# A change to a kernel

A Trainium2 kernel in Tile. Each change is traced through the code before it is run; then its result is given, and at the end why.

## The inputs

From the reference program:

~~~python
D_MODEL = 1024
BATCH = 1
SEQ = 256
DEPTH = 1
CHUNK = 64
Q_BLOCK = 128
POOL_WINDOWS = (2, 4, 8, 16)
N_POOL_GROUPS = len(POOL_WINDOWS)
POOL_GROUP_DIM = D_MODEL // 8
POOL_DIM = N_POOL_GROUPS * POOL_GROUP_DIM
N_HEADS = 8
HEAD_DIM = D_MODEL // 16
V_HEAD_DIM = 2 * HEAD_DIM
QK_DIM = N_HEADS * 2 * HEAD_DIM
V_DIM = N_HEADS * V_HEAD_DIM
IN_DIM = POOL_DIM + 2 * QK_DIM + V_DIM
D_FF = 4 * D_MODEL
N_BRANCHES = 2
EPS = 1e-6
GRID_W = 64
CTX_LEN = 256
MLA_HEADS = 8
MLA_NOPE = 64
MLA_ROPE = 32
MLA_QK = MLA_NOPE + MLA_ROPE
MLA_V = 64
Q_LORA = 384
KV_LORA = 256
NA_HEADS = 8
NA_DIM = 64
NA_WIN_H = 8
NA_WIN_W = 16
MIX_WIDTH = MLA_HEADS * MLA_V + NA_HEADS * NA_DIM
Q_COLS = Q_LORA + NA_HEADS * NA_DIM
KV_COLS = KV_LORA + MLA_ROPE + 2 * NA_HEADS * NA_DIM
N_GROUPS = 4
EXPERTS_PER_GROUP = 4
N_EXPERTS = N_GROUPS * EXPERTS_PER_GROUP
TOP_K_IN_GROUP = 2
D_EXPERT = 512
ROPE_THETA = 10000.0
NORM_EPS = 1e-6
MASK_VALUE = -1e30
_drawn_inputs = setup_inputs
def setup_inputs(seed=0):
    out = dict(first_inputs(seed))
    for name, value in second_inputs(seed + 1).items():
        if name != "x":
            out[name + "_2"] = value
    return out
def setup_inputs(seed=0):
    import zlib
    import numpy as np
    out = dict(_drawn_inputs(seed))
    spreads = {}
    factors = {'b_gate': 8.0,
     'ctx_2': 3.628,
     'b_mod_2': 5.407,
     'norm_attn_g_2': 8.0,
     'norm_ffn_g_2': 8.0,
     'q_a_norm_g_2': 8.0,
     'kv_a_norm_g_2': 8.0,
     'w_uq_2': 4.327,
     'na_rel_bias_2': 8.0,
     'b_router_group_2': 8.0,
     'b_router_expert_2': 31.8,
     'final_norm_g_2': 9.056}
    for name, (base, spread) in spreads.items():
        noise = np.random.default_rng([zlib.crc32(name.encode()), seed]).standard_normal(out[name].shape)
        drawn = base * np.exp(spread * noise) if base else spread * noise
        out[name] = __import__('jax').numpy.asarray(drawn.astype(out[name].dtype))
    for name, factor in factors.items():
        out[name] = (out[name] * factor).astype(out[name].dtype)
    return out
~~~

## The kernel

This version passes the check below. Parts that the changes do not touch are left out, as marked.

~~~python
import numpy as np
from contextlib import ExitStack, contextmanager
import concourse.bass as bass
import concourse.tile as tile
from concourse import bacc, mybir
from concourse._compat import with_exitstack
from concourse.bass_utils import run_bass_kernel_spmd
from concourse.masks import make_identity
F32 = mybir.dt.float32
F32R = mybir.dt.float32r
I32 = mybir.dt.int32
AF = mybir.ActivationFunctionType
OP = mybir.AluOpType
AX = mybir.AxisListType
PSUM = bass.MemoryType.PSUM
D = 1024
T = 256
H = 8
EPS = 1e-6
NEG = -1e30
LAMBDA_INIT = 0.2
SLOPES = [2.0 ** (-8.0 * (i + 1) / 8) for i in range(8)]
C_GMIX, C_BGATE, C_PSCALE, C_GFFN, C_GQ, C_GK, C_GSUB = 0, 8, 24, 28, 36, 37, 38
C_GATT, C_QA, C_KVA, C_C, C_CC = 39, 47, 50, 52, 60
C_BSH, C_BSC = 68, 76
NCOL = 84
FAR = 4096.0
CAP = 128.0
AHEAD_LOAD = 0
LAT_SFREE = 4.0
LAT_SQ = 2.2
LAT_RSTD = 4.5
LAT_K = 4.5
LAT_POOL = 4.5
LAT_NORM = 6.0
LAT_SM = 9.0
LAT_SPLIT = 3.0
# ... lines 38 to 43 left out
AHEAD_SPLIT = 300
CHAIN = 300
MM = 0.328
MODP = 0
MIXP = 1000
HEADP = 300
PREK = 1
XDVE = 4
WARM = 30
X1P = 300
ACC2 = (0, 1, 5, 7)
TPB = ((4, 5), (4, 5), (4, 4), (4, 3))
MODW = 512
NAVB = 0
ROUTE = 3000
FINP = 250
TLD = 16
XLD = 4
HID = 2
WARM2 = 0
SEQ = 1
LGM = 4
BESIDE = ("a0", "h0", "l0", "a1", "h1", "reduce", "summed", "l1", "newton", "group", "a2", "held")
XGS = ((0, 6), (1, 3))
OST = ("sq", None)
EARLY = (None, 0, 3)
HALF = 0
QDUP = 1
MS2 = 3
MS3 = 5
NAVP = 300
SCN = ()
SCM = ()
MODS = {9: 10, 10: 11, 11: 10}
MODQ = ((8,), (9,), (10,), (11,))
MODG = ((12,), (13,), (14,), (15,), (), (), (), ())
MODM = ((), (), (), ())
MODO = ((), (), (), ())
GUP = 0
ROT = (7, 12, 9, 4, 5, 8, None, None, None, None)
FFN_MOD = dict(enumerate(((0,), (1,), (16,), (2,), (3,), (17,), (4,), (5,), (18,), (6,), (7,), (19,), (20,), (21,), (22,), (23,))))
class Jobs:
    def __init__(self):
        self.clock = 0.0
        self.jobs = []
    def add(self, rank, gen):
        self.jobs.append([rank, self.clock, None, gen])
# ... lines 91 to 106 left out
def tile_two_blocks(ctx, tc, a, dbg=None, upto=99):
    nc = tc.nc
    consts = ctx.enter_context(tc.tile_pool(name="consts", bufs=1))
    act = ctx.enter_context(tc.tile_pool(name="act", bufs=1))
    wraw = ctx.enter_context(tc.tile_pool(name="wraw", bufs=4))
    whl = ctx.enter_context(tc.tile_pool(name="whl", bufs=4))
    wk = ctx.enter_context(tc.tile_pool(name="wk", bufs=2))
    dram = ctx.enter_context(tc.tile_pool(name="dram", bufs=1, space=bass.MemoryType.DRAM))
    pp = ctx.enter_context(tc.tile_pool(name="pp", bufs=1, space=PSUM))
    def big(slot, shape, dt, name):
        return act.tile(shape, dt, name=name, tag=f"B{slot}")
    def bank(i, name, dt=F32):
        return pp.tile([128, 512], dt, name=name, tag=f"P{i}")
    mm_i = [0]
    mm_banks = [(0, 1, 2)]
    def mmbank(name):
        b = mm_banks[0]
        mm_i[0] += 1
        return bank(b[mm_i[0] % len(b)], name)
    def dump(name, ap):
        if dbg is not None and name in dbg:
            nc.sync.dma_start(dbg[name], ap.bitcast(F32) if ap.dtype == F32R else ap)
    table = {"load": None, "uses": []}
    def order(later, earlier):
        tc.add_manual_dep(later, earlier.name, mybir.DependencyInfo(mybir.DependencyClass.NoSync,
                                                                    mybir.DependencyReason.DATA), reason="table order")
    def lut(*args, **kw):
        i = nc.scalar.activation(*args, **kw).ins
        if table["load"] is not None:
            order(i, table["load"])
        table["uses"].append(i)
        return i
    def use_table(name):
        i = nc.scalar.preload_act_table_set(name).ins
        for u in table["uses"]:
            order(i, u)
        table["load"] = i
        table["uses"] = []
    matmul, transpose = nc.tensor.matmul, nc.tensor.transpose
    def load(ap, shape=(128, 2048), slot=None):
        if slot is None:
            w = wraw.tile(list(shape), F32, name="w", tag="w")
        else:
            w = big(slot, list(shape), F32, "w")
        with tc.high_priority(offset=AHEAD_LOAD):
            nc.sync.dma_start(w, ap)
        return w
    early = []
    def split(src, n, after=None):
        hi = whl.tile([128, 1024], F32R, name="whi", tag="whi")[:, :n]
        lo = whl.tile([128, 1024], F32R, name="wlo", tag="wlo")[:, :n]
        with tc.high_priority(offset=AHEAD_SPLIT):
            i = nc.scalar.copy(hi, src).ins, nc.vector.tensor_sub(lo, src, hi).ins
            early[:] = [*early, *i][-4:]
        if after is not None:
            for n in range(2):
                order(i[n], after[n])
        return hi, lo
    def split_block(w, after=None, start=0):
        parts = [split(w[:, i * 1024:(i + 1) * 1024], 1024, after if i >= start else None) for i in range(2)]
        def at(idx, width):
            o = idx * width
            g, r = divmod(o, 1024)
            return parts[g][0][:, r:r + width], parts[g][1][:, r:r + width]
        return at
    def mm3(out, w, x, start, stop):
        i = matmul(out, w[0], x[0], start=start, stop=False).ins
        matmul(out, w[0], x[1], start=False, stop=False)
        matmul(out, w[1], x[0], start=False, stop=stop)
        return i
    def dense_pair(wsrc, xs, name, kt=8, pb=None, raw=None):
        w = split_block(load(wsrc) if raw is None else raw)
        ps = (pb or mmbank(name))
        for m in range(2):
            for k in range(kt):
                hi, lo = w(k, 256)
                mm3(ps[:, m * 256:(m + 1) * 256], (hi[:, m * 128:(m + 1) * 128], lo[:, m * 128:(m + 1) * 128]),
                    (xs[0][:, k, :], xs[1][:, k, :]), k == 0, k == kt - 1)
        return ps
    def dense_steps(ps, w, xs, groups=(range(8),), width=256):
# ... lines 187 to 201 left out
    cols = consts.tile([128, NCOL], F32, name="cols")
    nc.sync.dma_start(cols, a["cols"])
    cs = consts.tile([128, 16], F32, name="cs")
    lut(cs, cols[:, C_C:C_C + 16], AF.Silu)
    xT = big(0, [128, 8, T], F32, "xT")
    first = wraw.tile([128, 2048], F32, name="w", tag="w")
# ... lines 208 to 213 left out
    meanD = consts.tile([128, 1], F32, name="meanD")
    nc.gpsimd.memset(meanD, 1.0 / 1024)
    mean256 = consts.tile([128, 1], F32, name="mean256")
    nc.gpsimd.memset(mean256, 1.0 / 256)
    mean384 = consts.tile([128, 1], F32, name="mean384")
    nc.gpsimd.memset(mean384, 1.0 / 384)
    onesf = wk.tile([128, 128], F32, name="onesf", tag="nt", bufs=1)
    nc.gpsimd.memset(onesf, 1.0)
    ones_r = consts.tile([128, 128], F32R, name="ones_r")
    nc.vector.tensor_copy(ones_r, onesf)
    ones = ones_r.bitcast(F32)
    mean64 = consts.tile([128, 2], F32, name="mean64")
    nc.gpsimd.memset(mean64, 0.0)
    nc.gpsimd.memset(mean64[0:64, 0:1], 1.0 / 64)
    nc.gpsimd.memset(mean64[64:128, 1:2], 1.0 / 64)
    ident = consts.tile([128, 128], F32, name="ident")
    make_identity(nc, ident)
    warm = bank(7, "warm")
    for _ in range(WARM):
        nc.tensor.matmul(warm[:, 0:128], ones_r, ones_r, start=True, stop=True)
    dist = consts.tile([128, 384], F32, name="dist", tag="cA")
    pfix = consts.tile([128, 4, 16], F32, name="pfix", tag="cC")
    lam4 = consts.tile([128, 4], F32, name="lam4")
    neglam = lam4[:, 3:4]
    gq8 = consts.tile([128, 2], F32, name="gq8")
    def col(i, n=1):
        return cols[:, i:i + n]
    def small_inputs():
        nc.sync.dma_start(pfix, a["pfix"])
        nc.sync.dma_start(dist, a["dist"])
        lq = wk.tile([128, 256], F32, name="lq", tag="nt", bufs=1)
        nc.sync.dma_start(lq, a["lambda_qk"].to_broadcast([128, 256]))
        lscr = wk.tile([128, 64], F32, name="lscr", tag="am")
        nc.vector.tensor_tensor_reduce(out=lscr, in0=lq[:, 0:64], in1=lq[:, 64:128], scale=1.0, scalar=0.0,
# ... lines 248 to 250 left out
        lame = consts.tile([128, 2], F32, name="lame")
        lut(lame, lam4[:, 0:2], AF.Exp)
        nc.vector.tensor_sub(lam4[:, 2:3], lame[:, 1:2], lame[:, 0:1])
        nc.vector.tensor_scalar(lam4[:, 3:4], lam4[:, 2:3], -LAMBDA_INIT, None, op0=OP.add)
        nc.vector.tensor_scalar(gq8[:, 0:1], col(C_GQ), 0.125, None, op0=OP.mult)
        nc.vector.tensor_scalar(gq8[:, 1:2], col(C_GSUB), 1.0 - LAMBDA_INIT, None, op0=OP.mult)
    def scaled_split(hi, lo, src, gain):
        nc.scalar.activation(hi, src, AF.Copy, scale=gain)
        nc.vector.scalar_tensor_tensor(lo, src, gain, hi, op0=OP.mult, op1=OP.subtract)
    def copy_split(hi, lo, src):
        nc.scalar.copy(hi, src)
        nc.vector.tensor_sub(lo, src, hi)
    def small(n, name, bufs=2):
        return wk.tile([128, n], F32, name=name, tag=name, bufs=bufs)
    def rstd(out, v, n):
        y = small(16, "ry")[:, :n]
        t = small(16, "rt")[:, :n]
        lut(y, v, AF.Ln)
        e = lut(y, y, AF.Exp, scale=-0.5)
        nc.vector.tensor_mul(t, y, y)
        nc.vector.scalar_tensor_tensor(t, v, -0.5, t, op0=OP.mult, op1=OP.mult)
        nc.vector.scalar_tensor_tensor(out, t, 1.5, y, op0=OP.add, op1=OP.mult)
        return e
    def rstd_dve(out, v, n):
        y = small(4, "dy")[:, :n]
        t = small(4, "dt")[:, :n]
        nc.vector.tensor_scalar(y.bitcast(I32), v.bitcast(I32), 1, None, op0=OP.logical_shift_right)
        nc.vector.tensor_scalar(y.bitcast(I32), y.bitcast(I32), -1, 0x5f3759df, op0=OP.mult, op1=OP.add)
        for i in range(3):
            nc.vector.tensor_mul(t, y, y)
            nc.vector.scalar_tensor_tensor(t, v, -0.5, t, op0=OP.mult, op1=OP.mult)
            nc.vector.scalar_tensor_tensor(out if i == 2 else y, t, 1.5, y, op0=OP.add, op1=OP.mult)
    def squares(src):
        acc = None
        for p in range(4):
            sq = wk.tile([128, 2, T], F32, name="sq", tag="sq")
            nc.scalar.activation(sq, src[:, 2 * p:2 * p + 2, :], AF.Square)
            if acc is None:
                acc = wk.tile([128, T], F32, name="sqa", tag="ny")
                nc.vector.tensor_add(acc, sq[:, 0, :], sq[:, 1, :])
            else:
                nc.vector.tensor_add(sq[:, 0, :], sq[:, 0, :], sq[:, 1, :])
                nc.vector.tensor_add(acc, acc, sq[:, 0, :])
        return acc
    def mean_mm(ps, acc):
        for tb in range(2):
            matmul(ps[:, tb:tb + 1], acc[:, tb * 128:(tb + 1) * 128], meanD, start=True, stop=True)
    def rows_of_cols(ps, c):
        for tb in range(2):
            matmul(ps[:, tb * 128:(tb + 1) * 128], c[:, tb:tb + 1].to_broadcast([128, 128]), ident,
                             start=True, stop=True)
    macc = {}
    MOD_SLOT = {0: 5, 1: 6, 4: 7, 5: 8}
    @contextmanager
    def low_priority(n):
        p = tc.cur_priority
        tc.cur_priority = p + n
        yield
        tc.cur_priority = p + (tc.cur_priority - p - n)
    def mod_block(i, slot=None):
        j, kk = divmod(i, 4)
        w = load(a["w_mod"][i], slot=slot)
        if kk == 0:
            macc[j] = (slot12[:, 0:D] if j == 2 else slot12[:, 1536:2560] if j == 3 else
                       big(MOD_SLOT[j], [128, 2, D] if j < 2 else [128, D], F32, "macc"))
            if j >= 2:
                nc.gpsimd.memset(macc[j], 0.0)
                nc.sync.dma_start(macc[j][0:1, :], a["b_mod"][j:j + 1, :])
        accs = [macc[j][:, 0], macc[j][:, 1]] if j < 2 else [macc[j]]
        with low_priority(MODP):
            for k2 in range(2):
                for n, acc in enumerate(accs):
                    c = cs[:, n * 8 + kk * 2 + k2:n * 8 + kk * 2 + k2 + 1]
                    for o in range(0, D, MODW):
                        m = acc[:, o:o + MODW]
                        src = w[:, k2 * D + o:k2 * D + o + MODW]
                        if j < 2 and kk == 0 and k2 == 0:
                            nc.vector.tensor_scalar(m, src, c, None, op0=OP.mult)
                        else:
                            nc.vector.scalar_tensor_tensor(m, src, c, m, op0=OP.mult, op1=OP.add)
    def mod_sums(j):
        if j < 4:
            accs = [macc[j][:, 0], macc[j][:, 1]] if j < 2 else [macc[j]]
            ps = bank(7, "mod")
            for n in range(len(accs)):
                for m in range(8):
                    matmul(ps[:, n * 8 + m:n * 8 + m + 1], accs[n][:, m * 128:(m + 1) * 128], ones[:, 0:1],
                           start=True, stop=True)
            if j >= 2:
                nc.vector.tensor_copy({2: g1col, 3: sh2col}[j], ps[:, 0:8])
            else:
                p2 = ps[:, 0:16].rearrange("p (n m) -> p n m", n=2)
                d = mcol[:, j::2, :]
                nc.vector.tensor_add(d, p2, col(C_BSH + 8 * j, 8).unsqueeze(1).to_broadcast([128, 2, 8]))
                if j == 1:
                    nc.vector.scalar_tensor_tensor(d, d, 1.0, col(C_GATT, 8).unsqueeze(1).to_broadcast([128, 2, 8]),
                                                   op0=OP.add, op1=OP.mult)
            return
        parts = []
        for hf in range(2):
            f = slice(hf * 512, hf * 512 + 512)
            hi = wk.tile([128, 512], F32R, name="mhi", tag="ah")
            lo = wk.tile([128, 512], F32R, name="mlo", tag="al")
            copy_split(hi, lo, macc[j][:, f])
            parts.append((hi, lo))
        yield
        for hf in range(2):
            f = slice(hf * 512, hf * 512 + 512)
            ps = bank(7, "mod")
            matmul(ps, ones_r, parts[hf][0], start=True, stop=False)
            matmul(ps, ones_r, parts[hf][1], start=False, stop=True)
            if j == 4:
                nc.vector.scalar_tensor_tensor(a2row[:, f], ps, 1.0, a2row[:, f], op0=OP.add, op1=OP.mult)
            else:
                nc.scalar.copy(g2row[:, f], ps)
        yield
        if j == 4:
            ps = bank(7, "modc")
            for m in range(8):
                transpose(ps[:, m:m + 1], a2row[0:1, m * 128:(m + 1) * 128], ident[0:1, 0:1])
            nc.vector.tensor_copy(a2col, ps[:, 0:8])
    xh = big(1, [128, 8, T], F32R, "xh")
    xl = big(2, [128, 8, T], F32R, "xl")
    for k in range(8):
        if k < XDVE:
            g = col(C_GMIX + k)
            nc.vector.tensor_scalar(xh[:, k, :], xT[:, k, :], g, None, op0=OP.mult)
            nc.vector.scalar_tensor_tensor(xl[:, k, :], xT[:, k, :], g, xh[:, k, :], op0=OP.mult, op1=OP.subtract)
        else:
            scaled_split(xh[:, k, :], xl[:, k, :], xT[:, k, :], col(C_GMIX + k))
    xs = (xh, xl)
    slot12 = big(12, [128, 2560], F32, "macc")
    kxb = slot12[:, 1024:1536]
    mse = consts.tile([128, 2], F32, name="mse")
    epsq = consts.tile([128, 2], F32, name="epsq")
    rcol = consts.tile([128, 2], F32, name="rcol")
    rb = consts.tile([128, T], F32, name="rb", tag="cB")
# ... lines 388 to 397 left out
    J = Jobs()
    done = set()
    ups = []
    def when(*names):
        return lambda: all(n in done for n in names)
    def stats():
# ... lines 404 to 417 left out
        for b in range(2):
            nc.vector.tensor_mul(upad[:, 2 * b:2 * b + 2, 16:], ups[b].rearrange("p (m t) -> p m t", m=2),
                                 rb.unsqueeze(1).to_broadcast([128, 2, T]))
        wg = big(11, [128, 2, 512], F32R, "wg")
        wgh, wgl = wg[:, 0], wg[:, 1]
# ... lines 423 to 427 left out
    def pool_group(g, wgh, wgl):
# ... lines 429 to 431 left out
        while sh < w:
            nxt = wk.tile([128, 16 + T], F32, name="win", tag="sb0")
# ... lines 434 to 438 left out
        mixed = wk.tile([128, T], F32, name="pmix", tag="am")
        nc.vector.scalar_tensor_tensor(mixed, cur[:, 16:], 1.0 / w, upad[:, g, 16:], op0=OP.mult,
                                       op1=OP.subtract)
        mh = wk.tile([128, T], F32R, name="pmh", tag="ah")
        ml = wk.tile([128, T], F32R, name="pml", tag="al")
        copy_split(mh, ml, mixed)
        yp = bank(5, "yp")[:, :T]
        mm3(yp, (wgh[:, g * 128:(g + 1) * 128], wgl[:, g * 128:(g + 1) * 128]), (mh, ml), True, True)
        scaled_split(ypool_h[:, g, :], ypool_l[:, g, :], yp, col(C_PSCALE + g))
    def v_block(b):
        w = split_block(load(a["w_in"][10 + b]))
        ps = mmbank("v")
        for tb in range(2):
# ... lines 452 to 457 left out
        for tb in range(2):
# ... lines 459 to 461 left out
    def gate_block(g):
        half, j = divmod(g, 4)
        if gates[half] is None:
            gates[half] = big(10 + half, [128, 8, T], F32, "gate")
        ps = mmbank("gate")
        yield from dense_steps(ps, split_block(load(a["w_gate"][g])), xs)
        nc.vector.tensor_mul(gates[half][:, 2 * j:2 * j + 2, :], ps.rearrange("p (m t) -> p m t", m=2),
                             rb.unsqueeze(1).to_broadcast([128, 2, T]))
    pair = {}
    def qk_block(p, n):
        if n == 0:
            pair[p] = {"qk": big(5 + p % 2, [128, 4, 512], F32R, "qk"), "st": bank(7, "st"), "heads": 0}
        s = pair[p]
        w = split_block(load(a["w_in"][(2, 6)[n] + p]))
        ps = mmbank("q") if n == 0 else bank(2, "k")
        yield from dense_steps(ps, w, xs)
        sq = wk.tile([128, 512], F32, name="sq", tag="sq")
        nc.scalar.activation(sq, ps, AF.Square)
        if n == 0:
            scaled_split(s["qk"][:, 0, :], s["qk"][:, 1, :], ps, gq8[:, 0:1])
        J.add(1, qk_stats(p, n, sq, ps))
    def qk_stats(p, n, sq, ps):
# ... lines 484 to 489 left out
        if n == 0:
            return
        v = small(16, "qkv")
        nc.vector.tensor_add(v.rearrange("p (a t i) -> p a t i", a=4, t=2), s["st"][:, 0:16].rearrange(
            "p (a t i) -> p a t i", a=4, t=2), epsq.unsqueeze(1).unsqueeze(3).to_broadcast([128, 4, 2, 2]))
        r = small(16, "qkr")
        rstd(r, v, 16)
        sv = small(8, "qks")
        nc.vector.tensor_mul(sv, v[:, 0:8], r[:, 0:8])
        nc.scalar.copy(kxb.rearrange("p (a e) -> p a e", e=64), r[:, 8:16].unsqueeze(2).to_broadcast([128, 8, 64]))
        yield 0, LAT_RSTD
        kb_ps = bank(7, "kb_ps")
        for i in range(4):
            transpose(kb_ps[:, i * 128:(i + 1) * 128], kxb[:, i * 128:(i + 1) * 128], ident)
        nc.scalar.copy(kxb, kb_ps)
        kn = wk.tile([128, 512], F32, name="kn", tag="ny")
        nc.vector.scalar_tensor_tensor(kn, ps, col(C_GK), kxb, op0=OP.mult, op1=OP.mult)
        copy_split(s["qk"][:, 2, :], s["qk"][:, 3, :], kn)
        s["rq"], s["sv"] = r, sv
        yield 0.43, LAT_K
        done.add(("qk", p))
    PARTS = ((0, 128), (128, 256))
    s_free = [0.0]
    def head_lane(j):
        for p in range(4):
            yield 0, 0, when(("qk", p))
            yield 0, max(0.0, s_free[0] - J.clock)
            yield from head(p, j)
    def head(p, j):
        s = pair[p]
        qk, rq, sv = s["qk"], s["rq"], s["sv"]
        if "pv" not in s:
            s["pv"], s["mso"], s["eps0"] = bank(6, "pv"), small(4, "mso"), small(4, "eps0")
        pv, mso, eps0 = s["pv"], s["mso"], s["eps0"]
        h = 2 * p + j
        rqh = rq[:, j * 4:(j + 1) * 4]
        nsl = small(4, "nsl")
        nc.vector.tensor_scalar(nsl, sv[:, j * 4:(j + 1) * 4], -SLOPES[h], None, op0=OP.mult)
        mx = small(4, "mx")
        l = small(4, "l")
        sb = []
        for i in range(2):
# ... lines 532 to 534 left out
            bias = wk.tile([128, 384], F32, name="bias", tag="nt", bufs=1)
            st = wk.tile([128, 384], F32, name="sbias", tag=f"sb{i}")
# ... lines 537 to 545 left out
            sb.append(st)
        nmx = small(4, "nmx")
        nc.vector.scalar_tensor_tensor(nmx, mx, -1.0, rqh, op0=OP.mult, op1=OP.mult)
        for i in range(2):
            for qb, (c, n) in enumerate(PARTS):
                z = 2 * qb + i
                lut(sb[i][:, c:c + n], sb[i][:, c:c + n], AF.Exp, bias=nmx[:, z:z + 1],
                    scale=rqh[:, z:z + 1], accum_out=l[:, z:z + 1])
        rl = small(4, "rl")
        nc.vector.reciprocal(rl, l)
        lp = l.rearrange("p (t i) -> p t i", i=2)
        cc = small(2, "cc", 1)
        nc.vector.scalar_tensor_tensor(cc, lp[:, :, 0], neglam, rl.rearrange("p (t i) -> p t i", i=2)[:, :, 1],
                                       op0=OP.mult, op1=OP.mult)
        nc.vector.scalar_tensor_tensor(eps0[:, 2 * j:2 * j + 2], lp[:, :, 0], EPS, lp[:, :, 0], op0=OP.mult,
                                       op1=OP.mult)
        am = wk.tile([128, 384], F32, name="am", tag="am")
# ... lines 563 to 568 left out
        for i in range(3):
            transpose(tp[:, i * 128:(i + 1) * 128], am[:, i * 128:(i + 1) * 128], ident)
        ah = wk.tile([128, 384], F32R, name="ah", tag="ah")
        al = wk.tile([128, 384], F32R, name="al", tag="al")
# ... lines 573 to 586 left out
    def heads_norm(p):
        s = pair[p]
        pv, mso = s["pv"], s["mso"]
        ro = small(4, "ro")
        nc.vector.tensor_add(mso, mso, s["eps0"])
        rstd(ro, mso, 4)
        on = wk.tile([128, 512], F32, name="on", tag="ny")
# ... lines 594 to 598 left out
        for i in range(4):
            transpose(tp[:, i * 128:(i + 1) * 128], on[:, i * 128:(i + 1) * 128], ident)
        scaled_split(yah[:, 2 * p:2 * p + 2, :].rearrange("p m t -> p (m t)"),
                     yal[:, 2 * p:2 * p + 2, :].rearrange("p m t -> p (m t)"), tp, gq8[:, 1:2])
# ... lines 603 to 629 left out
    for m in range(8):
        for half in range(2):
            lut(gates[half][:, m, :], gates[half][:, m, :], AF.Sigmoid, bias=col(C_BGATE + 8 * half + m))
    use_table("natural_log_exp_and_others")
    dump("gate0", gates[0])
# ... lines 635 to 637 left out
    def run(gen):
        for _ in gen:
            pass
    wbp = None
    for p in range(4):
# ... lines 643 to 653 left out
        t1 = wk.tile([128, 512], F32, name="nt", tag="nt", bufs=1)
        t2 = wk.tile([128, 512], F32, name="sq", tag="sq")
        y = wk.tile([128, 512], F32, name="ny", tag="ny")
# ... lines 657 to 666 left out
    LATE = (range(6), range(6, 8))
# ... lines 668 to 670 left out
    for p in range(4):
        ps = mmbank("wo")
# ... lines 673 to 675 left out
        for k in (2 * p, 2 * p + 1):
            scaled_split(fh[:, k, :], fl[:, k, :], x1[:, k, :], col(C_GFFN + k))
        for i in MODO[p]:
            mod_block(i)
    r2 = consts.tile([128, T], F32, name="r2", tag="cB")
    def ffn_stats():
        acc = squares(x1)
        yield
        ms2 = bank(7, "ms2")
        mean_mm(ms2, acc)
        r2c = small(2, "mr")
        nc.vector.tensor_scalar(r2c, ms2[:, :2], EPS, None, op0=OP.add)
        nc.vector.reciprocal(r2c, r2c)
        yield
        r2_ps = bank(7, "r2_ps")
        rows_of_cols(r2_ps, r2c)
        nc.vector.tensor_copy(r2, r2_ps[:, :T])
    mcols = consts.tile([128, 64], F32, name="mcols", tag="cC")
    mcol = mcols[:, 0:32].rearrange("p (j m) -> p j m", j=4)
    g1col, sh2col, a2col, epsc = mcols[:, 32:40], mcols[:, 40:48], mcols[:, 48:56], mcols[:, 56:57]
    nc.gpsimd.memset(epsc, EPS)
    rows = big(11, [128, 2, D], F32, "rows")
    route = big(10, [128, 2048], F32, "route")
    route_at = [0]
    def take(*shape):
        n = int(np.prod(shape))
        r = route[:, route_at[0]:route_at[0] + n]
        route_at[0] += n
        if len(shape) == 2:
            r = r.rearrange("p (a b) -> p a b", a=shape[0])
        elif len(shape) == 3:
            r = r.rearrange("p (a b c) -> p a b c", a=shape[0], b=shape[1])
        return r
    a2row = take(D)
    nc.scalar.dma_start(a2row, a["ffn_g"].to_broadcast([128, D]))
    finrow, g2row = rows[:, 0], rows[:, 1]
    nc.scalar.dma_start(finrow, a["final_g"].to_broadcast([128, D]))
    def modulated(src, n, his, los, banks):
        acc = squares(src)
        yield
        ps = bank(banks[0], "ms")
        mean_mm(ps, acc)
        v = small(2, "mv")
        nc.vector.tensor_scalar(v, ps[:, :2], EPS, None, op0=OP.add)
        r = small(2, "mr")
        rstd(r, v, 2)
        yield
        ps = bank(banks[1], "mrow")
        rows_of_cols(ps, r)
        rrow = wk.tile([128, T], F32, name="rrow", tag="nt", bufs=1)
        nc.scalar.copy(rrow, ps[:, :T])
        for p in range(4):
            t = wk.tile([128, 2, T], F32, name="modt", tag="ny")
            f = wk.tile([128, 2, T], F32, name="modf", tag="am")
            nc.vector.tensor_mul(t, src[:, 2 * p:2 * p + 2, :], rrow.unsqueeze(1).to_broadcast([128, 2, T]))
            for m in range(2):
                k = 2 * p + m
                nc.scalar.activation(f[:, m, :], t[:, m, :], AF.Identity, bias=mcol[:, 2 * n, k:k + 1],
                                     scale=mcol[:, 2 * n + 1, k:k + 1])
            copy_split(his[:, 2 * p:2 * p + 2, :], los[:, 2 * p:2 * p + 2, :], f)
    ctx_state = {}
    def context():
        ctxT = big(3, [128, 8, T], F32, "ctxT")
        nc.sync.dma_start(ctxT, a["ctxT"])
        yield
        ch = big(4, [128, 8, T], F32R, "ch")
        cl = big(5, [128, 8, T], F32R, "cl")
        ctx_state["hc"] = (ch, cl)
        yield from modulated(ctxT, 1, ch, cl, (7, 7))
    plan = {0: [ffn_stats()], MS2: [mod_sums(2)], MS3: [mod_sums(3)], 6: [mod_sums(0)], 12: [mod_sums(1)], 11: [context()],
            13: [mod_sums(4)], 16: [mod_sums(5)]}
    live = []
    dn = [bank(3 + i, "dn") for i in range(4)]
    for s in range(17):
        if s < 16:
            ps = mmbank("up")
            run(dense_steps(ps, split_block(load(a["w_up"][s])), (fh, fl), LATE if s == 0 else (range(8),)))
            hr = wk.tile([128, 512], F32, name="ny", tag="ny")
            nc.scalar.activation(hr, ps, AF.Relu)
            hs = wk.tile([128, 512], F32, name="hs", tag="nt", bufs=1)
            nc.scalar.activation(hs, hr, AF.Square)
            hh = wk.tile([128, 512], F32R, name="hh", tag="sb0")
            hl = wk.tile([128, 512], F32R, name="hl", tag="sb1")
            copy_split(hh, hl, hs)
            nxt = (hh, hl)
# ... lines 761 to 773 left out
        for i in FFN_MOD.get(s, ()):
            mod_block(i)
        live += plan.get(s, [])
        for g in list(live):
            if next(g, "end") == "end":
                live.remove(g)
    x1b = big(0, [128, 8, T], F32, "x1b")
    with tc.high_priority(offset=X1P):
        for p in range(4):
            x1p = x1b[:, 2 * p:2 * p + 2, :]
            nc.vector.tensor_mul(x1p, dn[p].rearrange("p (m t) -> p m t", m=2), r2.unsqueeze(1).to_broadcast([128, 2, T]))
            nc.vector.tensor_add(x1p, x1p, x1[:, 2 * p:2 * p + 2, :])
    dump("x1b", x1b)
# ... lines 787 to 791 left out
    x1d = dram.tile([128, 8, T], F32, name="x1d")
    nc.scalar.dma_start(x1d, x1b)
    rope = consts.tile([128, 3, T], F32, name="rope", tag="cA")
    nc.scalar.dma_start(rope, a["rope"])
    foldf = wk.tile([128, 2, 128], F32, name="foldf", tag="sq")
    nc.scalar.dma_start(foldf, a["fold"])
    fold = consts.tile([128, 2, 128], F32R, name="fold", tag="cB")
    nc.vector.tensor_copy(fold, foldf)
    J = Jobs()
    done.clear()
    def tokens():
        g = modulated(x1b, 0, hxh, hxl, (7, 2))
        with tc.high_priority(offset=X1P):
            next(g)
        yield 0, 8.5
        with tc.high_priority(offset=X1P):
            next(g)
        yield 0.43, 1.8
        with tc.high_priority(offset=X1P):
            run(g)
        done.add("hx")
        yield 0.86
    def value_tile(slot):
        return big(slot, [128, 2, 8, 2, 64], F32R, "nav")
    def value_split(t, kb, heads, src):
        hi, lo = (t[:, kb, heads, n, :] for n in range(2))
        s = src.rearrange("p (h e) -> p h e", e=64)
        copy_split(hi, lo, s)
    nav = [value_tile(7), value_tile(8)]
    def na_values():
        wv = [split_block(load(a["w_in2"][4 + b])) for b in range(2)]
        yield
        for n in range(2):
            if n == 1:
                yield "context"
                yield 0, 3.0, when("hx")
            for b in range(2):
# ... lines 829 to 838 left out
    def proj(ps, w, c0, n, kt=8, width=256, x=None, koff=0):
        x = srcs[n] if x is None else x
        for k in range(kt):
            hi, lo = w(koff + k, width)
            mm3(ps, (hi[:, c0:c0 + 128], lo[:, c0:c0 + 128]), (x[0][:, k, :], x[1][:, k, :]), k == 0, k == kt - 1)
            yield MM
# ... lines 845 to 868 left out
    def ready(name, wait):
        yield 0, wait
        done.add(name)
    def softmax_pv(name, terms, v, h, o, bias=None, scales=None, tb2=(4, 5)):
        ps = []
        for qb in range(2):
            s = bank(2 + qb, "s2")
            for n, (q, k) in enumerate(terms):
                matmul(s, q[:, qb * 128:(qb + 1) * 128], k, start=(n == 0), stop=(n == len(terms) - 1))
            nm = small(1, "nm", 4)
            l = small(1, "l1", 4)
            p = wk.tile([128, 512], F32, name="p", tag=("sb0", "sq")[qb])
            if bias is None:
                nc.vector.reduce_max(nm, s, axis=AX.X, negate=True)
                nc.vector.tensor_scalar(nm, nm, scales[qb], None, op0=OP.mult)
                lut(p, s, AF.Exp, bias=nm, scale=scales[qb], accum_out=l)
            else:
                mx = small(1, "mx1", 2)
                nc.vector.tensor_tensor_reduce(out=p, in0=s, in1=bias[qb], scale=1.0, scalar=NEG, op0=OP.add,
                                               op1=OP.max, accum_out=mx)
                nc.vector.tensor_scalar(nm, mx, -1.0, None, op0=OP.mult)
                lut(p, p, AF.Exp, bias=nm, accum_out=l)
            nc.vector.reciprocal(l, l)
            if qb in (SCN if bias is not None else SCM):
                nc.vector.tensor_scalar(p, p, l, None, op0=OP.mult)
            else:
                nc.scalar.activation(p, p, AF.Copy, scale=l)
            ps.append(p)
        s_free[0] = J.clock + 0.435 * len(terms) + (LAT_S2 if bias is None else LAT_S1)
        done.add(name)
        yield 0.435 * len(terms), LAT_SM2 if bias is None else LAT_SM1
        pt = []
        for kp2 in range(2):
            tp = bank(tb2[kp2], "tp2")
            for i in range(2):
                for qb in range(2):
                    c = (2 * kp2 + i) * 128
                    transpose(tp[:, i * 256 + qb * 128:i * 256 + (qb + 1) * 128], ps[qb][:, c:c + 128], ident)
            ph = wk.tile([128, 512], F32R, name="ph", tag=("ah", "sb1")[kp2])
            pl = wk.tile([128, 512], F32R, name="pl", tag=("al", "am")[kp2])
# ... lines 909 to 919 left out
    def pair_out(kind, p, j):
        def o():
            if (kind, p) not in late:
                late[kind, p] = bank(6, "o2")
            return late[kind, p][:, j * 256:(j + 1) * 256]
        return o
    def head_end(kind, p, j):
        if kind not in late:
            late[kind] = big(0 if kind == "na" else 6, [128, 2, 4, T], F32R, "oT")
        r = slice(64 * j, 64 * j + 64)
        with tc.high_priority(offset=HEADP):
            o = late[kind, p][:, j * 256:(j + 1) * 256]
            s = wk.tile([128, 256], F32, name="os", tag=OST[0], bufs=OST[1])
            nc.scalar.copy(s[r], o[64:128])
            nc.vector.tensor_add(s[r], o[0:64], s[r])
            copy_split(late[kind][r, 0, p, :], late[kind][r, 1, p, :], s[r])
        done.add((kind, "out", p, j))
# ... lines 937 to 959 left out
    rq = consts.tile([128, 2], F32, name="rq")
    q2ms = consts.tile([128, 2], F32, name="q2ms")
# ... lines 962 to 964 left out
    def split_aside(w, slots):
        parts = []
        for i in range(2):
            t = big(slots[i], [128, 2048 if slots[i] != 12 else 2560], F32R, "aside")
            copy_split(t[:, 0:1024], t[:, 1024:2048], w[:, i * 1024:(i + 1) * 1024])
            parts.append(t)
        def at(idx, width):
            g, r = divmod(idx * width, 1024)
            return parts[g][:, r:r + width], parts[g][:, 1024 + r:1024 + r + width]
        return at
    def kv_lat(n, w):
        ps = bank(3, "kvl") if n == 0 else mmbank("kvl")
        for m in range(2):
            yield from proj(ps[:, m * 256:(m + 1) * 256], w, m * 128, n)
        J.add(1, kv_norm(n, ps))
    def kv_norm(n, ps):
        sq = wk.tile([128, 512], F32, name="sqk", tag="nt", bufs=1)
# ... lines 982 to 984 left out
        for m in range(2):
            for tb in range(2):
                c = m * 256 + tb * 128
                matmul(st[:, tb:tb + 1], sq[:, c:c + 128], mean256, start=(m == 0 and tb == 0), stop=(m == 1),
                       skip_group_check=True)
        v = small(2, "mv")
        nc.vector.tensor_scalar(v, st[:, :2], EPS, None, op0=OP.add)
        r = small(2, "mr")
        rstd(r, v, 2)
        yield 0.86, 2.0
        rows_of_cols(st[:, 256:512], r)
        rrow = wk.tile([128, T], F32, name="rrow", tag="nt", bufs=1)
        nc.scalar.copy(rrow, st[:, 256:512])
        y = wk.tile([128, 2, T], F32, name="kvy", tag="ny")
        for m in range(2):
            nc.vector.scalar_tensor_tensor(y[:, m, :], ps[:, m * 256:(m + 1) * 256], col(C_KVA + m), rrow,
                                           op0=OP.mult, op1=OP.mult)
        t = slice(n * 256, (n + 1) * 256)
# ... lines 1003 to 1005 left out
    def rope_q2():
# ... lines 1007 to 1010 left out
        ps = mmbank("kr")
# ... lines 1012 to 1021 left out
        t = wk.tile([128, 512], F32, name="krt", tag="nt", bufs=1)
        nc.scalar.copy(t[:, 0:256], ps[:, 0:256])
        nc.vector.tensor_mul(t[:, 256:512], ps[:, 256:512], rope[:, 2, :])
        th = wk.tile([128, 512], F32R, name="krh", tag="ny")
        tl = wk.tile([128, 512], F32R, name="krl", tag="ny")
# ... lines 1027 to 1029 left out
        ps = mmbank("kr2")
# ... lines 1031 to 1039 left out
    def q_part(m, ps):
        qsq[m] = wk.tile([128, T], F32, name="qsq", tag=("nt", "ny", "ny")[m], bufs=(1, None, None)[m])
        nc.scalar.activation(qsq[m], ps, AF.Square)
        scaled_split(lat["q"][:, 0, m, :], lat["q"][:, 1, m, :], ps, col(C_QA + m))
    def q_stats(ms):
        st = bank(7, "qst")
        for n, m in enumerate(ms):
            for tb in range(2):
                matmul(st[:, tb:tb + 1], qsq[m][:, tb * 128:(tb + 1) * 128], mean384, start=(n == 0 and tb == 0),
                       stop=(n == len(ms) - 1), skip_group_check=True)
        yield 0.43 * len(ms)
        if len(ms) == 1:
            nc.vector.tensor_scalar(q2ms, st[:, :2], EPS, None, op0=OP.add)
            return
        v = small(2, "mv")
        nc.vector.tensor_add(v, st[:, :2], q2ms)
        rstd(rq, v, 2)
        nc.vector.tensor_scalar(rq, rq, 96.0 ** -0.5, None, op0=OP.mult)
    def q_lat():
        w = split_block(load(a["w_in2"][8]))
        ps = mmbank("ql")
        for m in range(2):
            yield from proj(ps[:, m * 256:(m + 1) * 256], w, m * 128, 1)
            q_part(m, ps[:, m * 256:(m + 1) * 256])
    def ml_values():
        vm.extend([value_tile(1), value_tile(2)])
        wuvh, wuvl = split(load(a["w_uv"], (128, 1024)), 1024)
        for kb in range(4):
            ps = mmbank("vm")
            c = slice(kb * 128, (kb + 1) * 128)
            for k in range(2):
                mm3(ps, (kvn[:, 0, k, c], kvn[:, 1, k, c]),
                    (wuvh[:, k * 512:(k + 1) * 512], wuvl[:, k * 512:(k + 1) * 512]), k == 0, k == 1)
                yield 0.65
            value_split(vm[kb // 2], kb % 2, slice(0, 8), ps)
        done.add("vm")
    def ml_rotary():
        kp.extend([big(4, [128, 2, 2, 512], F32R, "kp0"), big(5, [128, 2, 2, 512], F32R, "kp1")])
        for b in range(2):
            for e in range(2):
                r = slice(64, 128) if e == 0 else slice(0, 64)
                nc.scalar.copy(kp[b][r, 0, e, :], lat["kr"][r, 0, :])
                nc.vector.tensor_copy(kp[b][r, 1, e, :], lat["kr"][r, 1, :])
    def mla_pair(p):
# ... lines 1084 to 1093 left out
        qf = wk.tile([128, 512], F32, name="qf", tag="ny")
# ... lines 1095 to 1110 left out
    def feed2():
# ... lines 1112 to 1114 left out
        for s in v:
            if s == "context":
                yield from kv_lat(0, w)
            else:
# ... lines 1119 to 1140 left out
    def rest():
        for g in live:
            for _ in g:
                yield 0.86, 1.0
    wr = take(8, 20)
    nc.scalar.dma_start(wr, a["w_router"])
    br = take(20)
    nc.scalar.dma_start(br, a["b_router"].to_broadcast([128, 20]))
    rt = take(20)
    nc.scalar.dma_start(rt, a["rt"])
    wra = take(8, 20)
    def tables():
        yield 0, 0, when(("na", 1, 0))
        nc.vector.tensor_mul(wra, wr, a2col.unsqueeze(2).to_broadcast([128, 8, 20]))
        ps = bank(7, "rb")
        for k in range(8):
            matmul(ps[:, 0:20], sh2col[:, k:k + 1].to_broadcast([128, 128]), wr[:, k, :], start=(k == 0), stop=(k == 7))
        nc.vector.tensor_add(br, br, ps[:, 0:20])
        yield 0.9
    raw_i = [0]
    first, pre = [], []
    def eload(ap):
        k = raw_i[0]
        raw_i[0] += 1
        return load(ap, slot=EARLY[k] if k < len(EARLY) else ROT[(k - len(EARLY)) % len(ROT)])
    acc2 = []
    wo_w = {}
    def mixed_tile(k, m):
        if m % 2 == 0 and len(acc2) < 4:
            acc2.append(bank(ACC2[m // 2], "wo2"))
        oT = late["na"] if k >= 4 else late["ml"]
        hi, lo = wo_w[k // 2](k % 2, 1024)
        c = slice(m * 128, (m + 1) * 128)
        o = acc2[m // 2][:, (m % 2) * 256:(m % 2 + 1) * 256]
        x = oT[:, 0, k % 4, :], oT[:, 1, k % 4, :]
        matmul(o, hi[:, c], x[0], start=k == 4 and m % 2 == 0, stop=False, skip_group_check=True)
        matmul(o, hi[:, c], x[1], start=False, stop=False, skip_group_check=True)
        return matmul(o, lo[:, c], x[0], start=False, stop=k == 3, skip_group_check=True).ins
# ... lines 1179 to 1201 left out
    beforef = wk.tile([128, 128], F32, name="beforef", tag="ny")
    nc.scalar.dma_start(beforef, a["before"])
    both = consts.tile([128, 264], F32R, name="before", tag="cA")
    before, minus, offs = both[:, 0:128], both[:, 128:256], both[:, 256:264]
# ... lines 1206 to 1210 left out
    x2d = dram.tile([T, D], F32, name="x2d")
# ... lines 1212 to 1217 left out
    with tc.high_priority(offset=ROUTE):
        for p in range(4):
# ... lines 1220 to 1227 left out
            for tb in range(2):
                sq = wk.tile([128, 256], F32, name="sqx", tag="sq")
# ... lines 1230 to 1240 left out
    r2h = consts.tile([128, 2], F32R, name="r2h")
    r2l = take(2)
    L = take(2, 20)
# ... lines 1244 to 1252 left out
        for tb in range(2):
            nc.vector.scalar_tensor_tensor(L[:, tb, :], lg[:, tb * 32:tb * 32 + 20], r2x[:, tb:tb + 1], br,
                                           op0=OP.mult, op1=OP.add)
    def sequence(*groups):
        for g, n in zip(groups[:-1], groups[1:]):
            for later in n:
                for earlier in g:
                    order(later, earlier)
    def b4(ap, n=4):
        return ap.unsqueeze(2).to_broadcast([128, 2, n])
    def first_max(oh, v, m):
        eq = take(2, 4)
        mi = take(2)
        nc.vector.reduce_max(m, v, axis=AX.X)
        for tb in range(2):
            nc.vector.scalar_tensor_tensor(eq[:, tb, :], v[:, tb, :], m[:, tb:tb + 1], rt[:, 0:4], op0=OP.is_equal, op1=OP.mult)
        nc.vector.tensor_reduce(mi, eq, axis=AX.X, op=OP.min)
        return nc.vector.tensor_tensor(oh, rt[:, 0:4].unsqueeze(1).to_broadcast([128, 2, 4]), b4(mi), op=OP.is_equal).ins
    gl = L[:, :, 0:4]
    ohr = consts.tile([128, 2, 4], F32R, name="ohr")
# ... lines 1273 to 1289 left out
        for tb in range(2):
# ... lines 1291 to 1293 left out
    for p in range(4):
        c = slice(p * 256, (p + 1) * 256)
        rows = xps[p].rearrange("p (t c) -> p t c", t=2)
        t = wk.tile([128, 2, 256], F32, name="x2a", tag="am")
# ... lines 1298 to 1301 left out
        x2 = wk.tile([128, 2, 256], F32, name="x2", tag="al")
# ... lines 1303 to 1321 left out
    for tb in range(2):
# ... lines 1323 to 1333 left out
    nc.vector.reduce_sum(gw, ge, axis=AX.X)
# ... lines 1335 to 1348 left out
    nc.vector.reduce_sum(ew, ee, axis=AX.X)
# ... lines 1350 to 1360 left out
    most = consts.tile([128, 1], I32, name="most")
    def experts(part):
        use_table("silu_and_others")
        tgt = slot
        iota = wk.tile([128, 512], F32, name="iota", tag="ny")
        nc.scalar.dma_start(iota, a["iota"])
        S = []
        SR = []
        with tc.high_priority(offset=ROUTE):
# ... lines 1370 to 1373 left out
            for r in (r2h.bitcast(F32), r2l):
                for tb in range(2):
                    t = wk.tile([128, 512], F32R, name="S", tag=f"sb{tb}")
# ... lines 1377 to 1391 left out
        XG = [[], []]
# ... lines 1393 to 1414 left out
        def gate_up_part(e, n, b, w):
            sl = slice(e // 4 * 128, e // 4 * 128 + 128)
            for k in range(4):
                mm3(gu_banks[e, n], (XG[0][b][:, k, sl], XG[1][b][:, k, sl]), w(k, 512), b == 0 and k == 0, b == 1 and k == 3)
# ... lines 1419 to 1428 left out
        for tb in range(2):
            t = wk.tile([128, 512], F32, name="S1", tag=("ah", "al")[tb])
# ... lines 1431 to 1441 left out
        idx = consts.tile([128, 4], I32, name="idx", tag="idx")
        nc.vector.tensor_scalar(idx, fi, -1.0, rt[:, 10:11], op0=OP.mult, op1=OP.add)
        z = {}
        def residual(g):
            if g == 0:
                z["pair"] = big(2, [128, 2, D], F32, "z")
            z[g] = z["pair"][:, g % 2, :]
            nc.gpsimd.memset(z[g], 0.0)
            nc.gpsimd.indirect_dma_start(out=z[g], out_offset=None, in_=x2d[:, :],
                                         in_offset=bass.IndirectOffsetOnAxis(ap=idx[:, g:g + 1], axis=0),
                                         bounds_check=T - 1, oob_is_err=False)
        ybank = {}
        def gate_up(e):
            for n, name in enumerate(("e_gate", "e_up")):
                gu_banks[e, n] = bank((e % 2) * 2 + n, "gu")
                for b in range(2):
                    gate_up_part(e, n, b, split_block(eload(a[name][e, b])))
        def hidden(e):
            g, i = divmod(e, 4)
            sg = wk.tile([128, 512], F32, name="sg", tag="ny")
            lut(sg, gu_banks[e, 0], AF.Silu)
            h = wk.tile([128, 512], F32, name="h", tag="am")
# ... lines 1464 to 1471 left out
            th = wk.tile([128, 512], F32R, name="th", tag="ah")
            tl = wk.tile([128, 512], F32R, name="tl", tag="al")
# ... lines 1474 to 1495 left out
        def finish(g):
            ts = []
            with tc.high_priority(offset=CHAIN):
                for hf in range(2):
                    t = wk.tile([128, 512], F32, name="zt", tag=("sb0", "sb1")[hf])
                    nc.vector.tensor_mul(t, ybank[g][hf], g2row[:, hf * 512:hf * 512 + 512])
                    ts.append(t)
            with tc.high_priority(offset=CHAIN) if g == 3 else tc.high_priority(offset=FINP):
                finish_rows(g, ts)
        def finish_rows(g, ts):
            zz = z[g]
            mz = take(4)
            for hf in range(2):
                f = slice(hf * 512, hf * 512 + 512)
                added = nc.vector.tensor_add(zz[:, f], zz[:, f], ts[hf]).ins
                sq = wk.tile([128, 512], F32, name="sqz", tag="sq")
# ... lines 1512 to 1539 left out
def kernel(**inputs):
    arrays = layout(inputs)
    nc = bacc.Bacc("TRN2", target_bir_lowering=False, num_devices=1)
    aps = {n: nc.dram_tensor(n, v.shape, F32, kind="ExternalInput").ap() for n, v in arrays.items()}
    aps["out"] = nc.dram_tensor("out", (T, D), F32, kind="ExternalOutput").ap()
    with tile.TileContext(nc) as tc:
        tile_two_blocks(tc, aps)
    r = run_bass_kernel_spmd(nc, [arrays], core_ids=[0])
    return r.results[0]["out"].reshape(1, T, D)
def cols_of(v):
    v = np.ascontiguousarray(v).reshape(-1)
    return v.reshape(-1, 128).T
def blocks(w, width):
    K, M = w.shape
    return np.ascontiguousarray(
        w.reshape(K // 128, 128, M // width, width).transpose(2, 1, 0, 3).reshape(M // width, 128, -1))
def layout(i):
# ... lines 1557 to 1639 left out
    rt[:, 11:19] = np.tile(np.arange(4) + 1 / 128, 2)
# ... lines 1641 to 1653 left out
~~~

## The check

Each version is built for the chip and then run in the instruction-level simulator with its race detector on. The run must end, and the outputs must be finite and agree with the reference within bounds. A version can fail by a data race, a semaphore race, a deadlock, NaN or inf, wrong values, a read of memory that it has not written, or a refusal by the build. The simulator fills memory that was never written with NaN and refuses most reads of bytes that still belong to an earlier tile. Tile gives a tile its slot at its first write; tiles of one tag take their slots in the order in which the code first writes them, while other ready work may be reordered; a deadlock over slots is found when the kernel is built.

## Change 1, to the kernel above

~~~diff
--- before.py
+++ after.py
@@ -72,7 +72,7 @@
 MS2 = 3
 MS3 = 5
 NAVP = 300
-SCN = ()
+SCN = (0, 1)
 SCM = ()
 MODS = {9: 10, 10: 11, 11: 10}
 MODQ = ((8,), (9,), (10,), (11,))
@@ -297,8 +297,7 @@
             matmul(ps[:, tb:tb + 1], acc[:, tb * 128:(tb + 1) * 128], meanD, start=True, stop=True)
     def rows_of_cols(ps, c):
         for tb in range(2):
-            matmul(ps[:, tb * 128:(tb + 1) * 128], c[:, tb:tb + 1].to_broadcast([128, 128]), ident,
-                             start=True, stop=True)
+            transpose(ps[:, tb * 128:(tb + 1) * 128], c[:, tb:tb + 1].to_broadcast([128, 128]), ident)
     macc = {}
     MOD_SLOT = {0: 5, 1: 6, 4: 7, 5: 8}
     @contextmanager
@@ -331,17 +330,19 @@
     def mod_sums(j):
         if j < 4:
             accs = [macc[j][:, 0], macc[j][:, 1]] if j < 2 else [macc[j]]
-            ps = bank(7, "mod")
+            sums = (small(16, "qkv")[:, :8 * len(accs)].rearrange("p (n m) -> p n m", m=8) if j < 2 else
+                    {2: g1col, 3: sh2col}[j].unsqueeze(1))
             for n in range(len(accs)):
-                for m in range(8):
-                    matmul(ps[:, n * 8 + m:n * 8 + m + 1], accs[n][:, m * 128:(m + 1) * 128], ones[:, 0:1],
-                           start=True, stop=True)
-            if j >= 2:
-                nc.vector.tensor_copy({2: g1col, 3: sh2col}[j], ps[:, 0:8])
-            else:
-                p2 = ps[:, 0:16].rearrange("p (n m) -> p n m", n=2)
+                for hf in range(2):
+                    ps = bank(7, "mod")
+                    for m in range(4):
+                        o = hf * 512 + m * 128
+                        transpose(ps[:, m * 128:(m + 1) * 128], accs[n][:, o:o + 128], ident)
+                    nc.vector.reduce_sum(sums[:, n, hf * 4:hf * 4 + 4], ps.rearrange("p (m k) -> p m k", m=4), axis=AX.X)
+                    yield
+            if j < 2:
                 d = mcol[:, j::2, :]
-                nc.vector.tensor_add(d, p2, col(C_BSH + 8 * j, 8).unsqueeze(1).to_broadcast([128, 2, 8]))
+                nc.vector.tensor_add(d, sums, col(C_BSH + 8 * j, 8).unsqueeze(1).to_broadcast([128, 2, 8]))
                 if j == 1:
                     nc.vector.scalar_tensor_tensor(d, d, 1.0, col(C_GATT, 8).unsqueeze(1).to_broadcast([128, 2, 8]),
                                                    op0=OP.add, op1=OP.mult)
~~~

### Trace

1. The diff, hunk by hunk.
 - `SCN = (0, 1)`: in `softmax_pv`, when `bias` is given, both `qb` take the VectorE `tensor_scalar(p, p, l, ...)` arm instead of the ScalarE `Copy` arm. Tags `sb0`, `sq`.
 - `rows_of_cols`: two `matmul(..., start=True, stop=True)` become two `transpose` calls on the same 128-column output slices, with `c` broadcast and `ident`.
 - `mod_sums`, `j < 4`: one-column matmuls against `ones` become four 128x128 transposes into bank 7 (tag P7), a `reduce_sum` into `sums` (tag `qkv` for j < 2, else `g1col` or `sh2col`), and a `yield` per half. The later `tensor_add` reads `sums` instead of PSUM.

2. `SCN`. With bias, `p` is written by `tensor_tensor_reduce`, then `lut(p, p, AF.Exp, bias=nm, accum_out=l)`, then `reciprocal(l, l)`, then `tensor_scalar(p, p, l, None, op0=OP.mult)`. `l` is a [128, 1] float32 scalar operand in SBUF, which the Trainium skill's VectorE page allows as a per-partition scalar. Input and output are the same AP, so there is no partial overlap. The value is p times l, as with the `Copy` scale. Tile's tracking of `p` and `l` orders it. Closed.

3. `rows_of_cols`. Old: out[i, j] = sum over k of c[k]·ident[k, j] = c[j]. The Trainium skill's TensorE page gives a transpose as `out = in.T @ identity`, which is the same c[j] in every row. Input, identity and output are [128, 128] float32, with PSUM output in the input's dtype.
 Question: does it disturb `kv_norm`, where the target is `st[:, 256:512]` beside `st[:, 0:2]`? The sums were read by `tensor_scalar(v, st[:, :2], ...)` before the `yield`, and no accumulation follows in columns 0:2. Only bits are cleared there, not data. The other visible callers use `r2c` and `r` from `small`, both F32. The call inside `stats` is left out. No fault in the printed lines.

4. `mod_sums`, arithmetic. Old column m held, on partition c, the sum over p of acc[p, m·128 + c]. New: for hf = 0, m = 0, o = 0; the transpose puts acc[p, c] at ps[c, p], and the reduce over k sums p. Last: hf = 1, m = 3, o = 896, sum index 4 + 3 = 7. The view `ps.rearrange("p (m k) -> p m k", m=4)` is [128, 4, 128] against an output of [128, 4].
 For j < 2, `sums` is [128, 2, 8], 16 columns of `qkv`, and all are written before `tensor_add`. For j = 2 and 3, `unsqueeze(1)` gives [128, 1, 8] with n = 0 only. VectorE reads one PSUM input and writes SBUF. Legal and right.

5. Bank 7 with one buffer. Does a generator hold P7 across its `yield` while another takes it? In `mod_sums` each `ps` is reduced before the `yield`; in `modulated` `ps` is copied before its `yield`; `ffn_stats` likewise. None of these three holds it, so no slot cycle arises here. The `qkv` tag has two buffers, and one tile is held per call.

6. Yields and scheduling. Formerly the `j < 4` branch had no `yield` before `return`, so a single `next` did everything. The driver is `live += plan.get(s, [])`, then `next(g, "end")` once per live generator per `s`. Now j = 2 or 3 needs three calls and j = 0 or 1 needs five (four yields, then the tail).

7. Trips by hand.
 - mod_sums(2), from s = 3: halves at 3 and 4, ends at 5.
 - mod_sums(3), from s = 5: halves at 5 and 6, ends at 7.
 - mod_sums(0), from s = 6: halves at 6, 7, 8, 9; at s = 10 the tail writes `mcol[:, 0::2, :]`, that is rows 0 and 2.
 - mod_sums(1), from s = 12: halves at 12, 13, 14, 15; at s = 16 the tail writes `mcol[:, 1::2, :]`, rows 1 and 3.
 The inputs are ready: `FFN_MOD` issues blocks 0 to 3 by s = 4 and blocks 4 to 7 by s = 10.

8. Who reads row 3, and when? `context()` enters at s = 11: its first `next` loads `ctxT` and yields. At s = 12 it enters `modulated(ctxT, 1, ...)`, runs `squares`, and yields. At s = 13 it does `mean_mm` and `rstd`, and yields. At s = 14 it does `rows_of_cols`, and then, with n = 1, `nc.scalar.activation(f[:, m, :], ..., bias=mcol[:, 2 * n, k:k + 1], scale=mcol[:, 2 * n + 1, k:k + 1])`. The bias is row 2, written at s = 10. The scale is row 3, whose writes are coded at s = 16. Before the change mod_sums(1) finished at s = 12, two trips ahead of this read.

9. Could the scheduler move the write ahead? Tile draws dependencies from the order in which instructions are traced, so the s = 16 write comes after the s = 14 read as a write-after-read. Reordering of ready work cannot reverse that, on any schedule.

10. What lies in row 3 at that time? `mcols` is [128, 64] under tag `cC`, one buffer, the tag `pfix` ([128, 4, 16], also 64 floats) had. Before s = 14 the printed writers of `mcols` are `memset(epsc, EPS)` (column 56), `g1col` (32:40), `sh2col` (40:48) and rows 0 and 2. Row 3 is columns 24:32, touched by none of them. Those bytes still belong to `pfix`, which `small_inputs` loaded by DMA. The simulator refuses such a read.

11. Remaining places. `mod_sums(4)` at s = 13 to 15 writes `a2col`, not row 3. `macc[0]` (tag B5) has its last read at s = 9, before `cl` takes B5 at s = 14. `macc[1]` (B6) has its last read at s = 15, before the `oT` tile uses it. `tokens` reads rows 0 and 1, after the loop, when both are written. Lines 787 to 791 are left out but come after the loop and cannot precede s = 14.

12. Weighing. The arithmetic, shapes and banks of the change hold. The new `yield` delays the tail of mod_sums(1) from s = 12 to s = 16, while `context` uses `mcol[:, 3, ...]` as its scale at s = 14. This is met on every schedule. The forecast is a refused read of bytes the tile never wrote, which still hold `pfix`; wrong values would follow only if that read were let through.

Verdict before the run: it reads memory that it has not written, or goes out of bounds (chance of passing: 3 in 100).

### Result

The version read memory that it had not written, or went out of bounds.

~~~text
RuntimeError: Attempt to read data for sbuf tensor mcols_3095 (id: 419) accessed memory that's potentially conflicting with
  - pfix_139 (line 235, id: 18)
~~~

## Trying a fix

Steps 8 and 10 found this fault. In the message `mcols_3095` (id 419) is the tile read, through row 3 of `mcol`; `pfix_139` (line 235, id 18) is the earlier `cC` tile whose bytes remain in columns 24:32.

~~~diff
--- before.py
+++ after.py
@@ -744,5 +744,5 @@
         ctx_state["hc"] = (ch, cl)
         yield from modulated(ctxT, 1, ch, cl, (7, 7))
-    plan = {0: [ffn_stats()], MS2: [mod_sums(2)], MS3: [mod_sums(3)], 6: [mod_sums(0)], 12: [mod_sums(1)], 11: [context()],
+    plan = {0: [ffn_stats()], MS2: [mod_sums(2)], MS3: [mod_sums(3)], 6: [mod_sums(0)], 10: [mod_sums(1)], 11: [context()],
             13: [mod_sums(4)], 16: [mod_sums(5)]}
     live = []
~~~

Block 7 is issued at s = 10, before the generators advance. The halves of `mod_sums(1)` then fall at 10 to 13 and its tail at 14. It entered `live` before `context`, so row 3 is written first in that trip. The `qkv` tag has two buffers, and `mod_sums(0)` ends first at s = 10. Bank 7 is never held over a yield there. A second hidden fault in later phases is the remaining risk; passing is likely. Chance of passing: 88 in 100.

The patched version passed the check.

The pass confirms that entry at s = 10 puts the row 3 write ahead of the read, and cures the fault while keeping every hunk of the change. The patched version was not run on a chip. Two trips between issuing block 7 and the first reduction are given up. The write and the read now share s = 14, so list order decides. No hunk was tested alone, and no other printed place needs mending.

## Why change 1 failed

The deciding rule is Tile's: dependencies follow traced order, so a write traced later cannot feed an earlier read. Before the change, `mod_sums(1)` had no `yield` ahead of its `return`, so one `next` at s = 12 finished it, two trips before the scale was read. A chip's result would be harmed too (not run): the scale would be whatever those bytes hold, likely old table values.

The trace in hindsight. The forecast was right, and by the right cause: steps 8 and 10 decide it, and the message confirms the stale owner. It does not name the reading instruction, but the patch that passed moves only `mod_sums(1)`, which writes rows 1 and 3, and in the printed lines only row 3 of these is read inside the loop by another generator, `context`.

Step 3 leaves `stats` open because its lines are left out. The patched version keeps the `SCN` change, the `transpose` calls in `rows_of_cols` and the transposed sums, so the check raises nothing against steps 2 to 4.

To carry over. When a change adds a `yield` to a generator that a loop steps once per trip, recount the trip of its last write, and compare it, list order included, with the trip at which anything else reads that data.
